# A change to a kernel

A Trainium2 kernel in raw Bass for eight cores. Each change is traced through the code before it is run; then its result is given, and at the end why.

## The inputs

From the reference program:

~~~python
D_MODEL = 1024
BATCH = 2
SEQ = 8192
DEPTH = 1
HEAD_DIM = 128
ATT_HEADS = 4
DILATED_PAIRS = ((128, 1), (512, 4), (2048, 16))
N_DIL_GROUPS = len(DILATED_PAIRS)
Q_W = N_DIL_GROUPS * ATT_HEADS * HEAD_DIM
KV_W = ATT_HEADS * HEAD_DIM
POOL_WINDOWS = (2, 4, 8, 16)
N_POOL_GROUPS = len(POOL_WINDOWS)
POOL_GROUP_DIM = 128
POOL_W = N_POOL_GROUPS * POOL_GROUP_DIM
MIX_W = KV_W + POOL_W
IN_W = Q_W + 2 * KV_W + POOL_W
BLOCK = 128
ROT_DIM = HEAD_DIM // 4
ROT_HALF = ROT_DIM // 2
ROPE_THETA = 500000.0
N_MEM = 256
X_HEADS = 4
X_W = X_HEADS * HEAD_DIM
D_FF = ((8 * D_MODEL // 3 + 255) // 256) * 256
EPS = 1e-6
NEG_INF = -1e30
kernel_name = "hybrid_pool_dilated_attn_block"
def setup_inputs(seed: int = 0) -> dict:
    key = jax.random.key(seed)
    ks = jax.random.split(key, 24)
    f32 = jnp.float32
    def w(k, shape, fan_in):
        return jax.random.normal(k, shape, f32) * (fan_in ** -0.5)
    def gain(k, shape):
        return 1.0 + 0.02 * jax.random.normal(k, shape, f32)
    x = jax.random.normal(ks[0], (BATCH, SEQ, D_MODEL), f32)
    mem = jax.random.normal(ks[1], (BATCH, N_MEM, D_MODEL), f32)
    offset = jax.random.randint(ks[2], (BATCH, 1), 0, 4096, dtype=jnp.int32)
    positions = jnp.arange(SEQ, dtype=jnp.int32)[None, :] + offset
    return {
        "x": x,
        "mem": mem,
        "positions": positions,
        "mix_norm_g": gain(ks[3], (DEPTH, D_MODEL)),
        "w_in": w(ks[4], (DEPTH, D_MODEL, IN_W), D_MODEL),
        "q_norm_g": gain(ks[5], (DEPTH, HEAD_DIM)),
        "k_norm_g": gain(ks[6], (DEPTH, HEAD_DIM)),
        "pool_w": w(ks[7], (DEPTH, N_POOL_GROUPS, POOL_GROUP_DIM, POOL_GROUP_DIM), POOL_GROUP_DIM),
        "pool_scale": gain(ks[8], (DEPTH, POOL_W)),
        "w_out": w(ks[9], (DEPTH, MIX_W, D_MODEL), MIX_W),
        "cross_norm_g": gain(ks[10], (DEPTH, D_MODEL)),
        "mem_norm_g": gain(ks[11], (DEPTH, D_MODEL)),
        "w_cq": w(ks[12], (DEPTH, D_MODEL, X_W), D_MODEL),
        "w_ckv": w(ks[13], (DEPTH, D_MODEL, 2 * X_W), D_MODEL),
        "cq_norm_g": gain(ks[14], (DEPTH, HEAD_DIM)),
        "ck_norm_g": gain(ks[15], (DEPTH, HEAD_DIM)),
        "w_co": w(ks[16], (DEPTH, X_W, D_MODEL), X_W),
        "ffn_norm_g": gain(ks[17], (DEPTH, D_MODEL)),
        "w_gate_up": w(ks[18], (DEPTH, D_MODEL, 2 * D_FF), D_MODEL),
        "w_down": w(ks[19], (DEPTH, D_FF, D_MODEL), D_FF),
    }
~~~

## The kernel

This version passes the check below. Parts that the changes do not touch are left out, as marked.

~~~python
import contextlib
import numpy as np
import concourse.bass as bass
import concourse.mybir as mybir
from concourse.bass_utils import run_bass_kernel_spmd
F32 = mybir.dt.float32
BF16 = mybir.dt.bfloat16
I32 = mybir.dt.int32
AF = mybir.ActivationFunctionType
ALU = mybir.AluOpType
EPOCH = 12000
NDMASEM = {"sp": 20, "pool": 6, "act": 8, "pe": 1, "dve": 1}
N_CORES = 8
TOK = 2048
HALO = 2048
D = 1024
DFF = 2816
PI = float(np.pi)
DBG = {}
class Op:
    __slots__ = ("eng", "emit", "deps", "needs_inc", "is_dma", "sem", "val", "prev_val", "idx", "cost", "nbytes", "pred", "succ",
                 "left", "ready", "start", "end")
# ... lines 23 to 39 left out
class Prog:
    ENGS = ("pe", "act", "dve", "pool", "sp")
    WINDOW = 160
    DMA_WINDOW = 40
    def __init__(self, nc):
        self.nc = nc
        self.streams = {e: [] for e in self.ENGS}
        self.ops = []
        self.last_w = {}
        self.readers = {}
# ... lines 50 to 54 left out
        after = [k[1] for k in writes if isinstance(k, tuple) and k[0] == "~"]
# ... lines 56 to 86 left out
    def op(self, eng, emit, reads=(), writes=(), cost=0.5):
        return self._add(eng, emit, reads, writes, False, cost)
    def dma(self, eng, emit, reads=(), writes=(), nbytes=0):
        o = self._add(eng, emit, reads, writes, True, 0.8 if eng == "pool" else 0.45, nbytes)
        o.needs_inc = True
        return o
    def order(self):
        SEM, DMA_LAT, BW, SHARE = 0.12, 2.0, 240e3, {"pool": 90e3, "hw": 190e3}
# ... lines 95 to 143 left out
    def finalize_and_emit(self, final_wait_ops):
# ... lines 145 to 151 left out
        with contextlib.ExitStack() as es:
            eng_sems = {}
            for e in self.ENGS:
                ne = max(1, -(-n_inc[e] // EPOCH))
                eng_sems[e] = [es.enter_context(nc.semaphore(f"s_{e}_{i}")) for i in range(ne)]
            dma_sems = {}
            for e in self.ENGS:
                dma_sems[e] = [es.enter_context(nc.semaphore(f"d_{e}_{i}")) for i in range(NDMASEM[e])]
# ... lines 160 to 207 left out
            with nc.Block() as block:
                @block.tensor
                def _(eh):
                    run_stream("pe", eh)
                @block.scalar
                def _(eh):
                    run_stream("act", eh)
                @block.vector
                def _(eh):
                    run_stream("dve", eh)
                @block.gpsimd
                def _(eh):
                    run_stream("pool", eh)
                @block.sync
                def _(eh):
                    run_stream("sp", eh)
            self.stats = stats
ARENA_BYTES = 207 * 1024
KB = 1024
C_CROSS, C_MEM, C_FFN, C_CQ, C_CK, C_MIX = 0, 8, 16, 24, 25, 26
C_CQS, C_EPS, C_HPI = 34, 35, 36
C_POS, C_INVF, C_ID, NCOL = 40, 72, 88, 216
SC = float(128.0 ** -0.5)
EPSV = 1e-6
def build_program():
    nc = bass.Bass("TRN2", target_bir_lowering=False)
    dt = lambda name, shape, dtp, kind="ExternalInput": nc.dram_tensor(name, shape, dtp, kind=kind).ap()
    xt_d = dt("xt", [32, 128, 1024], F32)
    xs_d = dt("xs", [32, 128, 1024], F32)
    xr_d = dt("xr", [4, 128, 4096], F32)
    mem_d = dt("memt", [128, 2048], F32)
    cols_d = dt("cols", [128, NCOL], F32)
    gain_d = dt("gains", [128, 256], F32)
    bm_d = dt("bm", [128, 1152], F32)
    mask_d = dt("masks", [128, 256 + 1024 + 4096], F32)
    w_in_d = dt("w_in_t", [6, 2, 128, 2048], F32)
    w_out_d = dt("w_out_t", [128, 8192], F32)
    w_cq_d = dt("w_cq_t", [128, 4096], F32)
    w_ckv_d = dt("w_ckv_t", [128, 8192], F32)
    w_co_d = dt("w_co_t", [128, 4096], F32)
    w_gu_d = dt("w_gu_t", [11, 128, 4096], F32)
    w_d_d = dt("w_d_t", [4, 128, 22 * 256], F32)
    pw_d = dt("pool_w_t", [128, 512], F32)
    psc_d = dt("pool_s_b", [128, 512], F32)
    outT = dt("outT", [D, TOK], F32, "ExternalOutput")
    v_dram = dt("v_scr", [4, 2 * TOK, 128], BF16, "Internal")
    es = contextlib.ExitStack()
    with es:
        arena = es.enter_context(nc.sbuf_tensor("arena", [128, ARENA_BYTES // 4], F32))
        psall = es.enter_context(nc.psum_tensor("psall", [128, 8 * 512], F32))
        psb = [psall[:, i * 512:(i + 1) * 512] for i in range(8)]
        P = Prog(nc)
        def view(off, nelem, dtp):
            off = int(round(off * KB)) if isinstance(off, float) else off
            sz = 2 if dtp == BF16 else 4
            assert off % 32 == 0, off
            nb = nelem * sz
            assert nb % 4 == 0 and off + nb <= ARENA_BYTES, (off, nb)
            v = arena[:, off // 4:(off + nb) // 4]
            if dtp != F32:
                v = v.bitcast(dtp)
            return v
        def ap2(v, p0, npart, col0, dims):
            pstride = v.ap[0][0]
            return bass.AP(v.tensor, v.offset + p0 * pstride + col0, [[pstride, npart]] + [list(d) for d in dims])
        def size(a):
            n = 1
            for d in list(a.ap)[1:]:
                n *= d[1]
            return n
        def nbytes(a):
            n = 4 if a.dtype != BF16 else 2
            for d in list(a.ap):
                n *= d[1]
            return n
        def MM(out, lhsT, rhs, start, stop, r, w):
            P.op("pe", lambda e: e.matmul(out, lhsT=lhsT, rhs=rhs, start=start, stop=stop), r, w, max(0.056, 0.003 + size(out) / 2400))
        def TR(out, in_, r, w):
            P.op("pe", lambda e: e.transpose(out=out, in_=in_, identity=ident), r, w, 0.057)
        def ACT(out, in_, func, r, w, bias=None, scale=None, acc=None):
            kw = {} if acc is None else {"accum_out": acc}
            if bias is not None:
                kw["bias"] = bias
            if scale is not None:
                kw["scale"] = scale
            P.op("act", lambda e: e.activation(out=out, in_=in_, func=func, **kw), r, w, 0.18 + 0.00085 * size(out))
        def dcost(eng, n, per):
            return 0.15 + 0.0021 * n if eng == "pool" else 0.13 + n * per
        def TT(eng, out, in0, in1, op, r, w):
            per = 0.00053 if out.dtype == BF16 and in0.dtype == BF16 and in1.dtype == BF16 else 0.00105
            P.op(eng, lambda e: e.tensor_tensor(out=out, in0=in0, in1=in1, op=op), r, w, dcost(eng, size(out), per))
        def TS(eng, out, in0, s1, s2, op0, op1, r, w):
            c = dcost(eng, size(out), 0.0007)
            if op1 is None:
                P.op(eng, lambda e: e.tensor_scalar(out=out, in0=in0, scalar1=s1, scalar2=None, op0=op0), r, w, c)
            else:
                P.op(eng, lambda e: e.tensor_scalar(out=out, in0=in0, scalar1=s1, scalar2=s2, op0=op0, op1=op1), r, w, c)
        def STT(out, in0, scalar, in1, op0, op1, r, w, acc=None):
            kw = {} if acc is None else {"accum_out": acc}
            P.op("dve", lambda e: e.scalar_tensor_tensor(out=out, in0=in0, scalar=scalar, in1=in1, op0=op0, op1=op1, **kw), r, w,
                 dcost("dve", size(out), 0.00105) + (0.1 if acc is not None else 0.0))
        def RED(out, in_, r, w):
            P.op("dve", lambda e: e.tensor_reduce(out=out, in_=in_, axis=mybir.AxisListType.X, op=ALU.add), r, w,
                 dcost("dve", size(in_), 0.00105))
        def CP(eng, out, in_, r, w):
            if eng == "act":
                ACT(out, in_, AF.Copy, r, w)
            else:
                P.op(eng, lambda e: e.tensor_copy(out=out, in_=in_), r, w, dcost(eng, size(out), 0.0009))
        def MEMSET(eng, out, val, w):
            P.op(eng, lambda e: e.memset(out, val), (), w, 0.2)
        def DMA(q, out, in_, r, w, **kw):
            return P.dma(q, lambda e: e.dma_start(out=out, in_=in_, **kw), r, w, nbytes(in_))
        def WLOAD(out, in_, w, r=()):
            return P.dma("pool", lambda e: e.dma_start(out=out, in_=in_, max_dma_last_dim=4096), r, w, nbytes(in_))
        cols = view(0, C_POS, F32)
        cload = view(12 * KB, NCOL, F32)
        ident = view(256, 128, BF16)
# ... lines 326 to 331 left out
        SS = view(6 * KB, 1024, F32)
        poolw = view(10 * KB, 512, BF16)
        stat = view(11 * KB, 256, F32)
        pooled = view(12 * KB, 4 * 2048, BF16)
        SLAB = [28 * KB + h * 20 * KB for h in range(4)]
        KT = [view(SLAB[h], 4096, BF16) for h in range(4)]
        QT = [[view(SLAB[h] + 8 * KB + g * 4 * KB, 2048, BF16) for g in range(3)] for h in range(4)]
        wch = [view(108 * KB + c * 8 * KB, 4096, BF16) for c in range(6)]
        xb = [view(156 * KB + i * 8 * KB, 4096, BF16) for i in range(3)]
        Z = 181 * KB + 256
        qs = [view(Z + i * 2 * KB, 1024, BF16) for i in range(3)]
        rt1 = [view(Z + 6 * KB + i * 2 * KB, 256, F32) for i in range(2)]
        rt2 = [view(Z + 7 * KB + i * 2 * KB, 256, F32) for i in range(2)]
        vst = [view(Z + 10 * KB + i * KB if i < 4 else SLAB[0] + 12 * KB + i * KB, 512, BF16) for i in range(8)]
        ust = [view(Z + 14 * KB + i * KB, 512, BF16) for i in range(3)]
        dst = [view(Z + 17 * KB + i * KB, 512, BF16) for i in range(2)]
        sqb1 = [view(Z + 19 * KB + i * KB, 512, BF16) for i in range(2)]
        junkD = view(Z + 21 * KB, 128, BF16)
        mk16 = view(202 * KB + 512, 256, BF16)
        mk4 = view(203 * KB, 1024, BF16)
        mk1_0 = view(205 * KB, 1024, BF16)
        wst = [view(SLAB[i] + 8 * KB, 2048, F32) for i in range(4)]
        def over(keys):
            return [("~", k) for k in keys]
        def col(i, p0=0, n=128):
            return cols[p0:p0 + n, i:i + 1]
        CONSTS = ["cols"]
        def xs(T, kc):
            b = T // 4
            return xb[(b + 2) % 3][:, (T % 4) * 1024 + kc * 128:(T % 4) * 1024 + kc * 128 + 128]
        def load_w(c, hf, r=()):
            n = 2 * load_w.order.index(c) + hf
            i = n % 4
            DMA("sp", wst[i], w_in_d[c, hf], list(r), [("ws", i)])
            return i
        load_w.order = [0, 1, 3, 4, 5, 2]
        def scale_w(c, hf, engs):
            i = (2 * load_w.order.index(c) + hf) % 4
            for k in range(4):
                kc = hf * 4 + k
                out = wch[c][:, kc * 512:(kc + 1) * 512]
                in_ = wst[i][:, k * 512:(k + 1) * 512]
                e = engs[k % len(engs)]
                if e == "act":
                    ACT(out, in_, AF.Copy, [("ws", i), "cols"], [("w", c, kc)], scale=col(C_MIX + kc))
                else:
                    TS(e, out, in_, col(C_MIX + kc), None, ALU.mult, None, [("ws", i), "cols"], [("w", c, kc)])
        def load_x(T0, n, r=()):
            b = T0 // 4
            o = xb[(b + 2) % 3][:, (T0 % 4) * 1024:(T0 % 4 + n) * 1024].rearrange("p (t c) -> p t c", t=n)
            DMA("pool", o, xt_d[T0:T0 + n].rearrange("t p c -> p t c"), list(r),
                [("x", T0 + t) for t in range(n)] + [("~", ("x", T0 + t - 12)) for t in range(n)])
        posi = cload[:, C_POS:C_POS + 32].bitcast(I32)
        posf = view(21 * KB, 32, F32)
        invf = cload[:, C_INVF:C_INVF + 16]
        psc = view(22 * KB, 512, F32)
        pwf = view(24 * KB, 512, F32)
        DMA("sp", cload, cols_d, (), ["cload"])
        load_w(0, 0)
        load_x(0, 1)
        load_w(0, 1)
        load_x(1, 1)
        DMA("act", view(1 * KB, 256, F32), gain_d, (), ["gains0"])
        load_x(2, 1)
        load_x(3, 1)
        load_w(1, 0, r=[("ws", 0)])
        load_w(1, 1, r=[("ws", 1)])
        load_x(4, 2)
        load_x(6, 2)
        MEMSET("dve", ones, 1.0, ["ones"])
        CP("dve", cols, cload[:, 0:C_POS], ["cload"], ["cols", "eps"])
        CP("dve", ident, cload[:, C_ID:C_ID + 128], ["cload"], ["ident"])
        ang = view(13 * KB, 512, F32)
        kf = view(15 * KB, 512, F32)
# ... lines 406 to 411 left out
        RND = 12582912.0
# ... lines 413 to 428 left out
        def st(base, i, n=1):
            return stat[:, base + i:base + i + n]
        bankc = {"n": 0}
        pend = {}
        def at(slot, f):
            pend.setdefault(slot, []).append(f)
        def run_slot(slot):
            for f in pend.pop(slot, ()):
                f()
        NB = 5
        def unit(T, c):
            bk = bankc["n"] % NB
            bankc["n"] += 1
            for kc in range(8):
                MM(psb[bk], xs(T, kc), wch[c][:, kc * 512:(kc + 1) * 512], kc == 0, kc == 7,
                   [("x", T), ("w", c, kc)], [("ps", bk)])
            return bk
        ROW0 = 18
        rowb = [view(SLAB[i + 1] + 16 * KB, 1024, F32) for i in range(3)] + [view(202 * KB + 512, 1024, F32)]
        def row_i(T):
            return T % 3 if T < 20 else 3
        def load_row(T):
            DMA("sp", rowb[row_i(T)], xs_d[T], (), [("xrow", row_i(T))])
        def gunit(T):
            i = T % 8
            if T < ROW0:
                for kc in range(8):
                    MM(psb[7][:, 0:128], xs(T, kc), xs(T, kc), kc == 0, kc == 7, [("x", T)], [("ps", 7)])
                STT(junkD, psb[7][:, 0:128], 1.0 / D, ident, ALU.mult, ALU.mult, [("ps", 7), "ident"], [("s0", i)], acc=st(S0, i))
            else:
                j = row_i(T)
                ACT(rowb[j], rowb[j], AF.Square, [("xrow", j)], [("xrow", j), ("s0", i)], scale=float(D) ** -0.5, acc=st(S0, i))
            TS("dve", st(EP, i), st(S0, i), 128 * EPSV, 128 * EPSV * EPSV, ALU.mult, ALU.add, [("s0", i)], [("ep", i)])
            ACT(st(RR, i), st(S0, i), AF.Ln, [("s0", i), "eps"], [("rr", i)], bias=col(C_EPS))
            ACT(st(RR, i), st(RR, i), AF.Exp, [("rr", i)], [("rr", i)], scale=-0.5)
        qcnt = {"n": 0, "t": 0, "tr": 0, "c": 0}
        def qk_norm(slot, bk, j):
            n = qcnt["c"]
            qcnt["c"] += 1
            si, bi = qcnt["n"] % 4, n % 2
            def f():
                ACT(sqb1[bi], psb[bk], AF.Square, [("ps", bk)], [("sqb", bi)])
                RED(st(SQ, si * 8 + j * 4, 4), sqb1[bi].rearrange("p (h d) -> p h d", h=4), [("sqb", bi)], [("ssq", si, j)])
            at(slot + 1, f)
        def qk_pair(slot, T, items):
            p = qcnt["n"]
            qcnt["n"] += 1
# ... lines 476 to 480 left out
            def lnexp():
                a = st(RQ, si * 8, nh)
                ACT(a, st(SQ, si * 8, nh), AF.Ln, [("ssq", si, j) for j in range(len(items))] + [("ep", ti)], [("rq", si)],
                    bias=st(EP, ti))
                ACT(a, a, AF.Exp, [("rq", si)], [("rq", si)], scale=-0.5)
            def stts(j):
                bk, kind, g = items[j]
                gn = gq if kind == "q" else gk
                for h in range(4):
                    STT(q_[:, j * 512 + h * 128:j * 512 + (h + 1) * 128], psb[bk][:, h * 128:(h + 1) * 128],
                        st(RQ, si * 8 + j * 4 + h), gn, ALU.mult, ALU.mult, [("ps", bk), ("rq", si), "gains"], [("qs", qi, j, h)])
# ... lines 492 to 506 left out
            def trs():
                b = 5 + qcnt["tr"] % 2
                qcnt["tr"] += 1
                pb = psb[b].bitcast(BF16)
                for h in range(nh):
                    TR(pb[:, h * 128:(h + 1) * 128], q_[:, h * 128:(h + 1) * 128], [("qs", qi, h // 4, h % 4), "ident"], [("ps", b)])
                for j, (_, kind, g) in enumerate(items):
                    if j == 1 and T < 31:
                        at(slot + 6, lambda j=j: evac(j, b))
                    else:
                        evac(j, b)
# ... lines 518 to 533 left out
            at(slot + 2, rope)
            at(slot + 5, trs)
        def v_post(slot, T, bk):
            i = T % 8 if T < 16 else T % 4
            def f():
                ACT(vst[i], psb[bk], AF.Copy, [("ps", bk), ("rr", T % 8)], [("vst", i)], scale=st(RR, T % 8))
                DMA("act", v_dram[:, T * 128:(T + 1) * 128, :].rearrange("h t d -> t h d"),
                    vst[i].rearrange("p (h d) -> p h d", h=4), [("vst", i)], [("vd", T)])
            at(slot + 1, f)
        def u_post(slot, T, bk):
            i = T % 3
            def f():
                ACT(ust[i], psb[bk], AF.Copy, [("ps", bk), ("rr", T % 8)], [("ust", i)], scale=st(RR, T % 8))
            at(slot + 1, f)
            if T < 16:
                return
            def conv():
                first = T == 16
                ip = (T - 1) % 3
                for g in range(4):
                    o = psb[7][:, g * 128:(g + 1) * 128]
                    MM(o, ust[i][:, g * 128:(g + 1) * 128], Bm[:, (512 if first else 0) + g * 128:(512 if first else 0) + (g + 1) * 128],
                       True, False, [("ust", i), "Bm"], [("ps", 7)])
                    MM(ap2(psb[7], 0, 128, g * 128, [[8, 16]]), ust[ip][:, g * 128:(g + 1) * 128], Bedge[:, g * 16:(g + 1) * 16],
                       False, not first, [("ust", ip), "Bedge"], [("ps", 7)])
                    if first:
                        MM(ap2(psb[7], 0, 128, g * 128, [[8, 16]]), ust[i][:, g * 128:(g + 1) * 128], Bedge[:, 64 + g * 16:64 + (g + 1) * 16],
                           False, True, [("ust", i), "Bedge"], [("ps", 7)])
                CP("act", dst[T % 2], psb[7], [("ps", 7)], [("dst", T % 2)])
            def pmm():
                for g in range(4):
                    MM(psb[7][:, g * 128:(g + 1) * 128], poolw[:, g * 128:(g + 1) * 128], dst[T % 2][:, g * 128:(g + 1) * 128],
                       True, True, ["poolw", ("dst", T % 2)], [("ps", 7)])
                o = ap2(pooled, 0, 128, (T - 16) * 8, [[2048, 4], [128, 16], [1, 8]])
                old = ["ang", "ang2", "kf", "cload", "posf", "psc", "pwf"] if T == 16 else []
                ACT(o, ap2(psb[7], 0, 128, 0, [[128, 4], [8, 16], [1, 8]]), AF.Copy, [("ps", 7)], [("pooled", T - 16)] + old)
            at(slot + 2, conv)
            at(slot + 3, pmm)
        seq = [("k", t) for t in range(4)] + [("v", t) for t in range(4)]
        seq += [u for t in range(4, 16) for u in (("k", t), ("v", t))]
        seq += [u for t in range(16, 20) for u in (("v", t), ("k", t))]
        seq += [u for t in range(16, 20) for u in (("q0", t), ("q1", t))]
        seq += [("q2", t) for t in range(16, 20)] + [("u", t) for t in range(15, 20)]
        for t in range(20, 32):
            seq += [("v", t), ("q0", t), ("q1", t), ("q2", t), ("kq", t)] + ([("u", t)] if t < 28 else [])
        seq += [("u", t) for t in range(28, 32)]
        chunk = {"k": 0, "kq": 0, "v": 1, "u": 2, "q0": 3, "q1": 4, "q2": 5}
        both = ["dve", "act"]
        mixed = ["act", "dve", "act", "pool"]
        todo = {("v", 0): [lambda: scale_w(1, 0, both), lambda: scale_w(1, 1, both)],
                ("v", 1): [lambda: load_x(8, 2)], ("v", 3): [lambda: load_x(10, 2)], ("k", 6): [lambda: load_x(12, 4)], ("k", 9): [lambda: load_x(16, 4)],
                ("k", 8): [lambda: load_w(3, 0, r=[("x", 11)]), lambda: load_w(3, 1, r=[("x", 11)])],
                ("k", 11): [lambda: load_w(4, 0), lambda: load_w(4, 1)],
                ("k", 12): [lambda: scale_w(3, 0, mixed)], ("k", 13): [lambda: scale_w(3, 1, mixed)],
                ("k", 14): [lambda: load_w(5, 0), lambda: load_w(5, 1), lambda: DMA("sp", psc, psc_d, (), ["psc"]),
                            lambda: DMA("sp", pwf, pw_d, (), ["pwf"])],
                ("k", 16): [lambda: scale_w(4, 0, both), lambda: scale_w(4, 1, both), lambda: load_w(2, 0), lambda: load_w(2, 1)],
                ("v", 18): [lambda: scale_w(5, 0, mixed), lambda: scale_w(5, 1, mixed),
                            lambda: TT("dve", poolw, pwf, psc, ALU.mult, ["pwf", "psc"], ["poolw"])],
                ("q0", 16): [lambda: load_x(20, 4), lambda: WLOAD(view(2 * KB, 1024, BF16), bm_d[:, 0:1024], ["Bm"]),
                             lambda: WLOAD(Bedge, bm_d[:, 1024:1152], ["Bedge"]),
                             lambda: scale_w(2, 0, both), lambda: scale_w(2, 1, both)],
                ("v", 20): [lambda: load_x(24, 4)],
                ("v", 31): [lambda: WLOAD(view(202 * KB + 512, 2304, BF16), mask_d[:, 0:2304], ["mk16", "mk4", ("mk1", 0)] + over([("xrow", 3)]))],
                ("v", 24): [lambda: load_x(28, 4)], ("v", 29): [lambda: load_v(0, 0)]}
        VB = [164 * KB, 124 * KB]
        wkeys = lambda cs: [("w", c, kc) for c in cs for kc in range(8)]
        vb_old = [[("x", T) for T in range(20, 28)], wkeys([2, 3, 4])]
        v16 = [view(VB[i], 4096, BF16) for i in range(2)]
        v4 = [view(VB[i] + 8 * KB, 2560, BF16) for i in range(2)]
        v1 = [view(VB[i] + 13 * KB, 17 * 128, BF16) for i in range(2)]
# ... lines 605 to 609 left out
        stage1_small = [("qs", i, j, h) for i in range(3) for j in range(2) for h in range(4)] + [("rt1", i) for i in range(2)] + [("rt2", i) for i in range(2)] + \
                       [("vst", i) for i in range(4)] + [("ust", i) for i in range(3)]
        def load_v(h, part=None, r=()):
            i = h % 2
            old = over(vb_old[i]) if h < 2 else []
            vd = v_dram[h]
            dep = {0: range(28), 1: range(28, 32), None: range(32)}[part]
            allv = [("vd", T) for T in dep] + list(r)
            o16 = v16[i].rearrange("p (a c) -> p a c", a=2)
            s16 = vd.rearrange("(a p r) d -> p a (r d)", a=2, r=16)
            o4, s4 = v4[i].rearrange("p (a c) -> p a c", a=5), vd[1536:4096].rearrange("(a p r) d -> p a (r d)", a=5, r=4)
            o1, s1 = v1[i].rearrange("p (a c) -> p a c", a=17), vd[1920:4096].rearrange("(a p) d -> p a d", a=17)
            if part is None:
                DMA("sp", o16, s16, allv, [("v16", i)] + old)
                DMA("sp", o4, s4, allv, [("v4", i)] + old)
                DMA("sp", o1, s1, allv, [("v1", i)] + old)
            elif part == 0:
                DMA("sp", o16[:, 0:1, :], s16[:, 0:1, :], allv, [("v16a", i)] + old)
                DMA("sp", o16[0:96, 1:2, :], s16[0:96, 1:2, :], allv, [("v16b", i)] + old)
                DMA("sp", o4[:, 0:4, :], s4[:, 0:4, :], allv, [("v4a", i)] + old)
                DMA("sp", o1[:, 0:13, :], s1[:, 0:13, :], allv, [("v1a", i)] + old)
            else:
                DMA("sp", o16[96:128, 1:2, :], s16[96:128, 1:2, :], allv + [("v16a", i), ("v16b", i)], [("v16", i)] + old)
                DMA("sp", o4[:, 4:5, :], s4[:, 4:5, :], allv + [("v4a", i)], [("v4", i)] + old)
                DMA("sp", o1[:, 13:17, :], s1[:, 13:17, :], allv + [("v1a", i)], [("v1", i)] + old)
        slot = 0
        seen = set()
        held = {}
        for kind, T in seq:
# ... lines 639 to 666 left out
        def late_loads():
            WLOAD(view(142 * KB, 3072, BF16), mask_d[:, 2304:5376], [("mk1", i) for i in (1, 2, 3)] + [("~", k) for k in wkeys([4, 5])])
            load_v(1, r=[("mk1", 1)])
        def wout_loads():
            for i in range(2):
                WLOAD(wout[:, i * 4096:(i + 1) * 4096], w_out_d[:, i * 4096:(i + 1) * 4096], [("wout", i)] + over(stage1_small),
                      r=[("v16", 1)])
# ... lines 674 to 730 left out
        def PV_stage(u):
# ... lines 732 to 740 left out
            for n_, (pc, n, _, _, vt, (oc, od)) in enumerate(its):
                o = ap2(psb[nb_], 0, 128, oc, od)
                MM(o, vt, pt[:, pc:pc + n], first and n_ == 0, g == 0 and n_ == len(its) - 1, [vkey, ("pt", pi)], [("ps", nb_)])
            if g == 2:
                dens = [(ap2(pt, 0, 128, hf * 128, [[256, 4], [1, 128]]), 0, [[1, 512]]) for hf in range(2)]
            elif g == 1:
                dens = [(pt[:, 512:1024], 0, [[64, 2], [128, 4], [1, 64]]), (pt[:, 0:256], 32, [[128, 4], [1, 64]]),
# ... lines 748 to 750 left out
                        (pt[:, 960:1024], 0, [[120, 2], [128, 4], [1, 8]])]
            for n_, (mv, oc, od) in enumerate(dens):
                MM(ap2(psb[db_], 0, 128, oc, od), ones, mv, first and n_ == 0, g == 0 and n_ == len(dens) - 1,
                   ["ones", ("pt", pi)], [("ps", db_)])
        def fin(c):
            h, r4 = c // 4, c % 4
            nb_, db_ = 4 + c % 2, 6 + c % 2
            rd = rdt[c % 2]
            old = [("~", k) for k in (wkeys([5]) if c == 0 else
                                      [("ust", i) for i in range(3)] + [("dst", i) for i in range(2)] if c == 1 else [])]
            ACT(rd, psb[db_], AF.Ln, [("ps", db_)], [("rd", c % 2)] + old)
            ACT(rd, rd, AF.Exp, [("rd", c % 2)], [("rd", c % 2)], scale=-1.0)
            TT("dve", attnT[:, h * 2048 + r4 * 512:h * 2048 + (r4 + 1) * 512], psb[nb_], rd, ALU.mult,
               [("ps", nb_), ("rd", c % 2)], [("attnT", h, r4)] + ([("~", k) for k in wkeys([0, 1])] if c == 0 else []))
        hT = view(28 * KB, 4 * 4096, F32)
        slabkeys = lambda h: [("KT", h, T) for T in range(32)] + [("QT", h, g, j) for g in range(3) for j in range(16)]
        def load_h(tb):
            old = {0: [0], 1: [0, 1], 2: [1, 2], 3: [2, 3]}[tb]
            DMA("sp", hT[:, tb * 4096:(tb + 1) * 4096], xr_d[tb], (),
                [("hT", oc, tb) for oc in range(8)] + over(k for s in old for k in slabkeys(s)) + over(["memf"] if tb == 2 else []))
        vkeys = lambda i: [("v16", i), ("v4", i), ("v1", i)]
        memf = view(60 * KB, 8 * 256, F32)
# ... lines 773 to 775 left out
        LAG = 2
        n_u = len(units)
        for u in range(n_u + LAG):
            run_slot(slot)
            slot += 1
            if u < n_u:
                S_stage(u)
            v = u - LAG
            if v >= 0:
# ... lines 785 to 792 left out
                if r4 == 3 and g == 0:
# ... lines 794 to 797 left out
                    if h == 2:
                        DMA("sp", memf, mem_d, (), ["memf"] + over(slabkeys(1)))
                        for i in range(2):
                            WLOAD(wckv[:, i * 4096:(i + 1) * 4096], w_ckv_d[:, i * 4096:(i + 1) * 4096],
                                  [("wckv", i)] + over(vkeys(0)))
                        load_h(1)
                    if h == 3:
                        WLOAD(wcq, w_cq_d, ["wcq"] + over(slabkeys(3)))
                        load_h(3)
                        WLOAD(wco, w_co_d, ["wco"] + over(slabkeys(3)))
        while pend:
            run_slot(min(pend))
# ... lines 810 to 816 left out
        kcT = view(202 * KB, 4 * 256, BF16)
        vc = view(204 * KB, 2 * 512, BF16)
        sqb = [view(2 * KB + i * KB, 512, BF16) for i in range(2)]
        sdr = view(10 * KB, 512, F32)
        Pc = [view(156 * KB + i * 2 * KB, 1024, BF16) for i in range(2)]
        rdn = view(160 * KB, 512, F32)
        hnh = view(108 * KB, 8 * 1024, BF16)
        old_rsq = over(["SS0", "SS1"])
        old_rsf = [old_rsq, over([("pt", i) for i in range(4)] + [("sg", 1)]),
                   over([("sqb", i) for i in range(2)] + [("dst", i) for i in range(2)]),
                   over([("rd", 1), ("sg", 0)] + stage1_small)]
        old_rsd = over(["cosT"])
        old_sq = over(["Bm"])
        old_sdr = over(["poolw"] + [(n_, i) for n_ in ("s0", "ep", "rr") for i in range(8)] +
                       [("rq", i) for i in range(4)] + [("ssq", i, j) for i in range(4) for j in range(2)])
        old_hn = [over(vkeys(1)), over(vkeys(1))]
        old_q = over(vkeys(1) + [("mk1", i) for i in (1, 2, 3)])
        old_oc = over(["memn", ("rd", 0)] + [("mk1", i) for i in (1, 2, 3)])
        SUMB, NUMB, DENB = 3, 6, 7
        def hv(oc, tb):
            return hT[:, tb * 4096 + oc * 512: tb * 4096 + (oc + 1) * 512]
        def mix_src(kc, tb):
            if kc < 4:
                return attnT[:, kc * TOK + tb * 512: kc * TOK + tb * 512 + 512], [("attnT", kc, tb)]
            return pooled[:, (kc - 4) * TOK + tb * 512:(kc - 4) * TOK + tb * 512 + 512], [("pooled", j) for j in range(16)]
        def rms_steps(src, srckey, dst, dstkey, gcol0, bank, width=512, extra=()):
            sq, sc = [], []
            A, B_, C_, E_ = [rsf[i][:, 0:width] for i in range(4)]
            on_act, on_pool = [0, 2, 4, 6, 7], [1, 3, 5]
            def act_sq(n):
                kc = on_act[n]
                if n == 0:
                    ACT(A, src(kc), AF.Square, [srckey(kc)], [("rsf", 0)] + old_rsf[0])
                else:
                    ACT(B_, src(kc), AF.Square, [srckey(kc)], [("rsf", 1)] + old_rsf[1])
                    TT("dve", A, A, B_, ALU.add, [("rsf", 0), ("rsf", 1)], [("rsf", 0)])
            def pool_sq(n):
                kc = on_pool[n]
                if n == 0:
                    TT("pool", C_, src(kc), src(kc), ALU.mult, [srckey(kc)], [("rsf", 2)] + old_rsf[2])
                else:
                    TT("pool", E_, src(kc), src(kc), ALU.mult, [srckey(kc)], [("rsf", 3)] + old_rsf[3])
                    TT("pool", C_, C_, E_, ALU.add, [("rsf", 2), ("rsf", 3)], [("rsf", 2)])
            for n in range(5):
                def f(n=n):
                    act_sq(n)
                    if n < 3:
                        pool_sq(n)
                sq.append(f)
            def m_():
                TT("dve", rsq[:, 0:width], A, C_, ALU.add, [("rsf", 0), ("rsf", 2)], ["rsq"] + old_rsq)
                MM(psb[bank][:, 0:width], ones, rsq[:, 0:width], True, True, ["rsq", "ones"], [("ps", bank)])
            for kc in range(8):
                def h_(kc=kc):
                    STT(dst(kc), src(kc), col(gcol0 + kc), rsd[:, 0:width], ALU.mult, ALU.mult,
                        [srckey(kc), "rsd", "cols"], [dstkey(kc)] + list(extra))
                sc.append(h_)
            def g_():
                d = rsd[:, 0:width]
                ACT(d, psb[bank][:, 0:width], AF.Ln, [("ps", bank), "eps"], ["rsd"] + old_rsd, bias=col(C_EPS), scale=1.0 / D)
                ACT(d, d, AF.Exp, ["rsd"], ["rsd"], scale=-0.5)
            return sq + [m_, g_] + sc
        ub = {"n": 0}
        def ubank():
            ub["n"] += 1
            return (ub["n"] - 1) % 3
        def O_units(tb):
            def f(oc):
                bank = ubank()
                for kc in range(8):
                    src, skeys = mix_src(kc, tb)
                    MM(psb[bank], wout[:, kc * 1024 + oc * 128: kc * 1024 + oc * 128 + 128], src, kc == 0, kc == 7,
                       [("wout", kc // 4)] + skeys, [("ps", bank)])
                TT("dve", hv(oc, tb), psb[bank], hv(oc, tb), ALU.add, [("ps", bank), ("hT", oc, tb)], [("hT", oc, tb)])
            return [lambda oc=oc: f(oc) for oc in range(8)]
        def C_units(tb):
            oct_ = ocT[tb % 2]
            def f(oc):
                bank = ubank()
                for kc in range(4):
                    MM(psb[bank], wco[:, kc * 1024 + oc * 128: kc * 1024 + oc * 128 + 128], oct_[:, kc * 512:(kc + 1) * 512],
                       kc == 0, kc == 3, ["wco", ("ocT", kc, tb % 2)], [("ps", bank)])
                TT("dve", hv(oc, tb), psb[bank], hv(oc, tb), ALU.add, [("ps", bank), ("hT", oc, tb)], [("hT", oc, tb)])
            return [lambda oc=oc: f(oc) for oc in range(8)]
        def R_steps(tb):
            h_ = hn[tb % 2]
            return rms_steps(lambda kc: hv(kc, tb), lambda kc: ("hT", kc, tb), lambda kc: h_[:, kc * 512:(kc + 1) * 512],
                             lambda kc: ("hn", kc, tb % 2), C_CROSS, SUMB, extra=old_hn[tb % 2])
        def F_steps(tb, bank):
            t2 = tb % 2
            return rms_steps(lambda kc: hv(kc, tb), lambda kc: ("hT", kc, tb),
                             lambda kc: hnh[:, kc * 1024 + t2 * 512: kc * 1024 + t2 * 512 + 512],
                             lambda kc: ("hnh", kc, t2), C_FFN, bank,
                             extra=over(("attnT", h, r) for h in range(4) for r in range(4)) if tb < 2 else ())
        def norm_tail(bank, w, gcol, gkey, out, outkeys, i):
            sb = psb[DENB][:, 0:w]
            MM(sb, ones, sqb[i][:, 0:w], True, True, [("sq", i), "ones"], [("ps", DENB)])
            d = sdr[:, 0:w]
            ACT(d, sb, AF.Ln, [("ps", DENB), "eps"], ["sdr"] + old_sdr, bias=col(C_EPS), scale=1.0 / 128)
            ACT(d, d, AF.Exp, ["sdr"], ["sdr"], scale=-0.5)
            STT(out, psb[bank][:, 0:w], col(gcol), d, ALU.mult, ALU.mult, [("ps", bank), "sdr", gkey], outkeys)
        sqn = {"n": 0}
        def sq_of(bank, w):
            i = sqn["n"] % 2
            sqn["n"] += 1
            ACT(sqb[i][:, 0:w], psb[bank][:, 0:w], AF.Square, [("ps", bank)], [("sq", i)] + old_sq)
            return i
# ... lines 924 to 926 left out
            def a(hh):
                bank = ubank()
                for kc in range(8):
                    MM(psb[bank], wcq[:, kc * 512 + hh * 128: kc * 512 + hh * 128 + 128], h_[:, kc * 512:(kc + 1) * 512],
                       kc == 0, kc == 7, ["wcq", ("hn", kc, tb % 2)], [("ps", bank)])
                held[hh] = (bank, sq_of(bank, 512))
            def b(hh):
                bank, i = held[hh]
                norm_tail(bank, 512, C_CQS, "cqs", q_[:, hh * 512:(hh + 1) * 512], [("qcT", hh, tb % 2)] + old_q, i)
# ... lines 936 to 938 left out
            def a(hh):
                for mt in range(2):
                    MM(psb[4 + mt], kcT[:, hh * 256 + mt * 128: hh * 256 + mt * 128 + 128], q_[:, hh * 512:(hh + 1) * 512], True, True,
                       [("kcT", hh), ("qcT", hh, tb % 2)], [("ps", 4 + mt)])
                ACT(Pc[hh % 2], psall[:, 4 * 512:6 * 512], AF.Exp, [("ps", 4), ("ps", 5)], [("pc", hh % 2)] + over(("pt", i) for i in range(4)))
            def b(hh):
                pc, pk = Pc[hh % 2], ("pc", hh % 2)
                for mt in range(2):
                    MM(psb[NUMB], vc[:, mt * 512 + hh * 128: mt * 512 + hh * 128 + 128], pc[:, mt * 512:(mt + 1) * 512], mt == 0, mt == 1,
                       [("vc", mt), pk], [("ps", NUMB)])
                for mt in range(2):
                    MM(psb[DENB], ones, pc[:, mt * 512:(mt + 1) * 512], mt == 0, mt == 1, ["ones", pk], [("ps", DENB)])
                ACT(rdn, psb[DENB], AF.Ln, [("ps", DENB)], ["rdn"] + over(("pt", i) for i in range(4)))
                ACT(rdn, rdn, AF.Exp, ["rdn"], ["rdn"], scale=-1.0)
                TT("dve", o_[:, hh * 512:(hh + 1) * 512], psb[NUMB], rdn, ALU.mult, [("ps", NUMB), "rdn"],
                   [("ocT", hh, tb % 2)] + old_oc)
# ... lines 955 to 961 left out
        def mem_norm_steps():
            return rms_steps(lambda kc: memf[:, kc * 256:(kc + 1) * 256], lambda kc: "memf", lambda kc: memn[:, kc * 256:(kc + 1) * 256],
                             lambda kc: "memn", C_MEM, SUMB, width=256,
                             extra=over(wkeys([5])))
        def mem_kv_steps():
            held = {}
            def a(hh):
                bank = ubank()
                for kc in range(8):
                    MM(psb[bank][:, 0:256], wckv[:, kc * 1024 + hh * 128: kc * 1024 + hh * 128 + 128], memn[:, kc * 256:(kc + 1) * 256],
                       kc == 0, kc == 7, [("wckv", kc // 4), "memn"], [("ps", bank)])
                held[hh] = (bank, sq_of(bank, 256))
            def b(hh):
                bank, i = held[hh]
                norm_tail(bank, 256, C_CK, "cols", kcT[:, hh * 256:(hh + 1) * 256], [("kcT", hh)] + over(["mk16", "mk4"]), i)
            def v(mt):
                bank = ubank()
                for kc in range(8):
                    MM(psb[bank], memn[:, kc * 256 + mt * 128: kc * 256 + mt * 128 + 128], wckv[:, kc * 1024 + 512: kc * 1024 + 1024],
                       kc == 0, kc == 7, [("wckv", kc // 4), "memn"], [("ps", bank)])
                CP("act", vc[:, mt * 512:(mt + 1) * 512], psb[bank], [("ps", bank)], [("vc", mt)] + over(["mk4", ("mk1", 0)]))
# ... lines 983 to 1018 left out
        def issue_load(k):
            kind, half, idx = tasks[k]
            wi = tbuf[k]
            if kind == "gu":
                WLOAD(wgu[wi], w_gu_d[idx], [("wgu", wi)] + over(("pooled", j) for j in range(16)))
            else:
                WLOAD(wdn[wi], w_d_d[idx], [("wdn", wi)] + over([("hn", kc, i) for kc in range(8) for i in range(2)] if wi == 0 else
                                                               ["wcq", "wco"]))
        issued = set()
        def issue_once(k):
            if k not in issued and k < len(tasks):
                issued.add(k)
                issue_load(k)
# ... lines 1032 to 1042 left out
        def popn(n, lst):
            for _ in range(n):
                if lst:
                    lst.pop(0)()
# ... lines 1047 to 1100 left out
def _tile_w(w, ncols_group):
    K, N = w.shape
    kc = K // 128
    ng = N // ncols_group
    t = w.reshape(kc, 128, ng, ncols_group).transpose(2, 1, 0, 3).reshape(ng, 128, kc * ncols_group)
    return np.ascontiguousarray(t)
def _order(n):
    return np.arange(n).reshape(n // 16, 4, 4).transpose(2, 1, 0).reshape(n)
def _tables(first):
# ... lines 1110 to 1129 left out
    def ok(qrel):
        d = qrel[None, :] - k
        return ((d >= 0) & (d <= 128)).astype(f32)
# ... lines 1133 to 1137 left out
    for kt in range(5):
        n = np.arange(64) if 1 <= kt <= 3 else (np.arange(32) + 32 if kt == 0 else np.arange(32))
        q = (4 * n[None, :] + mm).reshape(-1)
        m4[:, place[kt]:place[kt] + q.size] = ok(q) * (halo if kt == 0 else f32(1.0))
    m1 = np.zeros((128, 4096), f32)
    for r4 in range(4):
        for kt in range(17):
            n = np.arange(16) if 1 <= kt <= 15 else (np.arange(8) + 8 if kt == 0 else np.arange(8))
            q = (16 * n[None, :] + r4 + 4 * mm).reshape(-1)
            if kt % 2:
                pc = (kt // 2) * 64
# ... lines 1149 to 1155 left out
    return bm, np.concatenate([m16, m4, m1], axis=1)
_NC_CACHE = {}
def kernel(x, mem, positions, mix_norm_g, w_in, q_norm_g, k_norm_g, pool_w, pool_scale, w_out,
           cross_norm_g, mem_norm_g, w_cq, w_ckv, cq_norm_g, ck_norm_g, w_co, ffn_norm_g, w_gate_up, w_down):
    f32 = np.float32
    x = np.asarray(x, f32)
    mem = np.asarray(mem, f32)
    positions = np.asarray(positions, np.int32)
    B, S, _ = x.shape
    cpb = S // TOK
    w_in0 = np.asarray(w_in, f32)[0]
    order = [(1536, 2048), (2048, 2560), (2560, 3072), (0, 512), (512, 1024), (1024, 1536)]
    w_in_t = np.ascontiguousarray(np.stack([_tile_w(w_in0[:, a:b], 512)[0].reshape(128, 2, 2048).transpose(1, 0, 2) for a, b in order]))
    w_out_t = _tile_w(np.asarray(w_out, f32)[0], 1024)[0]
    w_cq_t = _tile_w(np.asarray(w_cq, f32)[0], 512)[0]
    w_ckv_t = _tile_w(np.asarray(w_ckv, f32)[0], 1024)[0]
    w_co_t = _tile_w(np.asarray(w_co, f32)[0], 1024)[0]
    wgu = np.asarray(w_gate_up, f32)[0]
    gate_t = _tile_w(wgu[:, :DFF], 256)
    up_t = _tile_w(wgu[:, DFF:], 256)
    w_gu_t = np.ascontiguousarray(
        np.concatenate([gate_t.reshape(11, 128, 8, 256), up_t.reshape(11, 128, 8, 256)], axis=3).reshape(11, 128, 4096))
    w_d_t = _tile_w(np.asarray(w_down, f32)[0], 256)
    pool_w_t = np.ascontiguousarray(np.asarray(pool_w, f32)[0].transpose(1, 0, 2).reshape(128, 512))
    pool_s_b = np.ascontiguousarray(np.repeat(np.asarray(pool_scale, f32).reshape(1, 512), 128, axis=0))
    cols = np.zeros((128, NCOL), f32)
    def colmat(v):
        v = np.asarray(v, f32).reshape(-1)
        return v.reshape(-1, 128).T
    cols[:, C_MIX:C_MIX + 8] = colmat(mix_norm_g)
    cols[:, C_CROSS:C_CROSS + 8] = colmat(cross_norm_g)
    cols[:, C_MEM:C_MEM + 8] = colmat(mem_norm_g)
    cols[:, C_FFN:C_FFN + 8] = colmat(ffn_norm_g)
    cols[:, C_CQ] = np.asarray(cq_norm_g, f32).reshape(-1)
    cols[:, C_CK] = np.asarray(ck_norm_g, f32).reshape(-1)
    gains = np.concatenate([np.repeat(np.asarray(k_norm_g, f32).reshape(1, 128), 128, axis=0),
                            np.repeat(np.asarray(q_norm_g, f32).reshape(1, 128), 128, axis=0)], axis=1)
    inv_freq = (500000.0 ** (-np.arange(0, 32, 2, dtype=np.float32) / np.float32(32))).astype(f32)
    cols[:, C_EPS] = EPSV
    cols[:, C_HPI] = PI / 2
    cols[:, C_INVF:C_INVF + 16] = inv_freq[None, :]
    cols[:, C_ID:C_ID + 128] = np.eye(128, dtype=f32)
    tabs = {True: _tables(True), False: _tables(False)}
    in_maps = []
    for c in range(N_CORES):
# ... lines 1201 to 1208 left out
        pp[HALO:] = positions[b, s0:s0 + TOK]
        xt = np.ascontiguousarray(xa.reshape(32, 128, 8, 128).transpose(0, 3, 2, 1).reshape(32, 128, 1024))
        xr = np.ascontiguousarray(xa[HALO:][_order(TOK)].reshape(4, 512, 8, 128).transpose(0, 3, 2, 1).reshape(4, 128, 4096))
        memt = np.ascontiguousarray(mem[b].reshape(256, 8, 128).transpose(2, 1, 0).reshape(128, 2048))
        bm, masks = tabs[s0 == 0]
        ccols = cols.copy()
        ccols[:, C_POS:C_POS + 32] = np.ascontiguousarray(pp.reshape(32, 128).T).view(f32)
        in_maps.append({
            "xt": xt, "xs": np.ascontiguousarray(xa.reshape(32, 128, 1024)), "xr": xr, "memt": memt, "cols": ccols, "gains": gains, "bm": bm, "masks": masks,
            "w_in_t": w_in_t, "w_out_t": w_out_t, "w_cq_t": w_cq_t, "w_ckv_t": w_ckv_t, "w_co_t": w_co_t,
            "w_gu_t": w_gu_t, "w_d_t": w_d_t, "pool_w_t": pool_w_t, "pool_s_b": pool_s_b,
        })
    if "nc" not in _NC_CACHE:
        _NC_CACHE["nc"] = build_program()
    nc = _NC_CACHE["nc"]
    res = run_bass_kernel_spmd(nc, in_maps, core_ids=list(range(N_CORES)))
    DBG["res"] = res
    out = np.empty((B, S, D), f32)
    for c in range(N_CORES):
# ... lines 1228 to 1232 left out
~~~

## The check

Each version is built for the chip and then run in the instruction-level simulator with its race detector on. The run must end, and the outputs must be finite and agree with the reference within bounds. A version can fail by a data race, a semaphore race, a deadlock, NaN or inf, wrong values, a read of memory that it has not written, or a refusal by the build. The simulator fills memory that was never written with NaN and refuses most reads of bytes that still belong to an earlier tile. The race detector takes semaphore waits and drains, with what follows from them, as order. Queue order serves between TensorE's matmuls and transposes, except in the row-tile case below; on another engine it does not order a compute instruction's write after an earlier compute instruction's read, whatever the distance. It also counts as data races, when nothing orders them, two engines on one PSUM bank and 32-partition quadrant, reads included; two matmuls from different row tiles of one tiling mode into one bank and quadrant; and two Pool instructions in which different Q7 cores both read or both write the same 16 partitions, the cores being counted from each operand's start partition. A wait on an engine's compute instruction covers its earlier compute instructions. Most reads of SBUF or PSUM bytes last written under another tensor's name are refused, padding included.

## Change 1, to the kernel above

~~~diff
--- before.py
+++ after.py
@@ -240,13 +240,14 @@
     gain_d = dt("gains", [128, 256], F32)
     bm_d = dt("bm", [128, 1152], F32)
     mask_d = dt("masks", [128, 256 + 1024 + 4096], F32)
-    w_in_d = dt("w_in_t", [6, 2, 128, 2048], F32)
+    w_in_d = dt("w_in_t", [5, 2, 128, 2048], F32)
     w_out_d = dt("w_out_t", [128, 8192], F32)
     w_cq_d = dt("w_cq_t", [128, 4096], F32)
     w_ckv_d = dt("w_ckv_t", [128, 8192], F32)
     w_co_d = dt("w_co_t", [128, 4096], F32)
     w_gu_d = dt("w_gu_t", [11, 128, 4096], F32)
     w_d_d = dt("w_d_t", [4, 128, 22 * 256], F32)
+    w_ut_d = dt("w_u_t", [128, 4096], F32)
     pw_d = dt("pool_w_t", [128, 512], F32)
     psc_d = dt("pool_s_b", [128, 512], F32)
     outT = dt("outT", [D, TOK], F32, "ExternalOutput")
@@ -344,7 +345,6 @@
         rt2 = [view(Z + 7 * KB + i * 2 * KB, 256, F32) for i in range(2)]
         vst = [view(Z + 10 * KB + i * KB if i < 4 else SLAB[0] + 12 * KB + i * KB, 512, BF16) for i in range(8)]
         ust = [view(Z + 14 * KB + i * KB, 512, BF16) for i in range(3)]
-        dst = [view(Z + 17 * KB + i * KB, 512, BF16) for i in range(2)]
         sqb1 = [view(Z + 19 * KB + i * KB, 512, BF16) for i in range(2)]
         junkD = view(Z + 21 * KB, 128, BF16)
         mk16 = view(202 * KB + 512, 256, BF16)
@@ -362,7 +362,7 @@
         def load_w(c, hf, r=()):
             n = 2 * load_w.order.index(c) + hf
             i = n % 4
-            DMA("sp", wst[i], w_in_d[c, hf], list(r), [("ws", i)])
+            DMA("sp", wst[i], w_in_d[c - (c > 2), hf], list(r), [("ws", i)])
             return i
         load_w.order = [0, 1, 3, 4, 5, 2]
         def scale_w(c, hf, engs):
@@ -376,6 +376,18 @@
                     ACT(out, in_, AF.Copy, [("ws", i), "cols"], [("w", c, kc)], scale=col(C_MIX + kc))
                 else:
                     TS(e, out, in_, col(C_MIX + kc), None, ALU.mult, None, [("ws", i), "cols"], [("w", c, kc)])
+        w_ut = view(SLAB[2] + 8 * KB, 4096, BF16)
+        def fold_u(kc, e):
+            bk = bankc["n"] % NB
+            bankc["n"] += 1
+            for g in range(4):
+                MM(psb[bk][:, g * 128:(g + 1) * 128], w_ut[:, g * 1024 + kc * 128:g * 1024 + (kc + 1) * 128],
+                   poolw[:, g * 128:(g + 1) * 128], g == 0, g == 3, [("ws", 2), "poolw"], [("ps", bk)])
+            out = wch[2][:, kc * 512:(kc + 1) * 512]
+            if e == "act":
+                ACT(out, psb[bk], AF.Copy, [("ps", bk), "cols"], [("w", 2, kc)], scale=col(C_MIX + kc))
+            else:
+                TS(e, out, psb[bk], col(C_MIX + kc), None, ALU.mult, None, [("ps", bk), "cols"], [("w", 2, kc)])
         def load_x(T0, n, r=()):
             b = T0 // 4
             o = xb[(b + 2) % 3][:, (T0 % 4) * 1024:(T0 % 4 + n) * 1024].rearrange("p (t c) -> p t c", t=n)
@@ -559,16 +571,10 @@
                     if first:
                         MM(ap2(psb[7], 0, 128, g * 128, [[8, 16]]), ust[i][:, g * 128:(g + 1) * 128], Bedge[:, 64 + g * 16:64 + (g + 1) * 16],
                            False, True, [("ust", i), "Bedge"], [("ps", 7)])
-                CP("act", dst[T % 2], psb[7], [("ps", 7)], [("dst", T % 2)])
-            def pmm():
-                for g in range(4):
-                    MM(psb[7][:, g * 128:(g + 1) * 128], poolw[:, g * 128:(g + 1) * 128], dst[T % 2][:, g * 128:(g + 1) * 128],
-                       True, True, ["poolw", ("dst", T % 2)], [("ps", 7)])
                 o = ap2(pooled, 0, 128, (T - 16) * 8, [[2048, 4], [128, 16], [1, 8]])
                 old = ["ang", "ang2", "kf", "cload", "posf", "psc", "pwf"] if T == 16 else []
                 ACT(o, ap2(psb[7], 0, 128, 0, [[128, 4], [8, 16], [1, 8]]), AF.Copy, [("ps", 7)], [("pooled", T - 16)] + old)
             at(slot + 2, conv)
-            at(slot + 3, pmm)
         seq = [("k", t) for t in range(4)] + [("v", t) for t in range(4)]
         seq += [u for t in range(4, 16) for u in (("k", t), ("v", t))]
         seq += [u for t in range(16, 20) for u in (("v", t), ("k", t))]
@@ -587,12 +593,14 @@
                 ("k", 12): [lambda: scale_w(3, 0, mixed)], ("k", 13): [lambda: scale_w(3, 1, mixed)],
                 ("k", 14): [lambda: load_w(5, 0), lambda: load_w(5, 1), lambda: DMA("sp", psc, psc_d, (), ["psc"]),
                             lambda: DMA("sp", pwf, pw_d, (), ["pwf"])],
-                ("k", 16): [lambda: scale_w(4, 0, both), lambda: scale_w(4, 1, both), lambda: load_w(2, 0), lambda: load_w(2, 1)],
+                ("k", 16): [lambda: scale_w(4, 0, both), lambda: scale_w(4, 1, both)],
+                ("k", 17): [lambda: WLOAD(w_ut, w_ut_d, [("ws", 2)])],
                 ("v", 18): [lambda: scale_w(5, 0, mixed), lambda: scale_w(5, 1, mixed),
                             lambda: TT("dve", poolw, pwf, psc, ALU.mult, ["pwf", "psc"], ["poolw"])],
                 ("q0", 16): [lambda: load_x(20, 4), lambda: WLOAD(view(2 * KB, 1024, BF16), bm_d[:, 0:1024], ["Bm"]),
                              lambda: WLOAD(Bedge, bm_d[:, 1024:1152], ["Bedge"]),
-                             lambda: scale_w(2, 0, both), lambda: scale_w(2, 1, both)],
+                             ],
+                ("q2", 16): [lambda: [fold_u(kc, both[kc % 2]) for kc in range(8)]],
                 ("v", 20): [lambda: load_x(24, 4)],
                 ("v", 31): [lambda: WLOAD(view(202 * KB + 512, 2304, BF16), mask_d[:, 0:2304], ["mk16", "mk4", ("mk1", 0)] + over([("xrow", 3)]))],
                 ("v", 24): [lambda: load_x(28, 4)], ("v", 29): [lambda: load_v(0, 0)]}
@@ -757,7 +765,7 @@
             nb_, db_ = 4 + c % 2, 6 + c % 2
             rd = rdt[c % 2]
             old = [("~", k) for k in (wkeys([5]) if c == 0 else
-                                      [("ust", i) for i in range(3)] + [("dst", i) for i in range(2)] if c == 1 else [])]
+                                      [("ust", i) for i in range(3)] if c == 1 else [])]
             ACT(rd, psb[db_], AF.Ln, [("ps", db_)], [("rd", c % 2)] + old)
             ACT(rd, rd, AF.Exp, [("rd", c % 2)], [("rd", c % 2)], scale=-1.0)
             TT("dve", attnT[:, h * 2048 + r4 * 512:h * 2048 + (r4 + 1) * 512], psb[nb_], rd, ALU.mult,
@@ -823,7 +831,7 @@
         hnh = view(108 * KB, 8 * 1024, BF16)
         old_rsq = over(["SS0", "SS1"])
         old_rsf = [old_rsq, over([("pt", i) for i in range(4)] + [("sg", 1)]),
-                   over([("sqb", i) for i in range(2)] + [("dst", i) for i in range(2)]),
+                   over([("sqb", i) for i in range(2)]),
                    over([("rd", 1), ("sg", 0)] + stage1_small)]
         old_rsd = over(["cosT"])
         old_sq = over(["Bm"])
@@ -1164,8 +1172,9 @@
     B, S, _ = x.shape
     cpb = S // TOK
     w_in0 = np.asarray(w_in, f32)[0]
-    order = [(1536, 2048), (2048, 2560), (2560, 3072), (0, 512), (512, 1024), (1024, 1536)]
+    order = [(1536, 2048), (2048, 2560), (0, 512), (512, 1024), (1024, 1536)]
     w_in_t = np.ascontiguousarray(np.stack([_tile_w(w_in0[:, a:b], 512)[0].reshape(128, 2, 2048).transpose(1, 0, 2) for a, b in order]))
+    w_u_t = np.ascontiguousarray(w_in0[:, 2560:3072].reshape(1024, 4, 128).transpose(2, 1, 0).reshape(128, 4096))
     w_out_t = _tile_w(np.asarray(w_out, f32)[0], 1024)[0]
     w_cq_t = _tile_w(np.asarray(w_cq, f32)[0], 512)[0]
     w_ckv_t = _tile_w(np.asarray(w_ckv, f32)[0], 1024)[0]
@@ -1215,7 +1224,7 @@
         ccols[:, C_POS:C_POS + 32] = np.ascontiguousarray(pp.reshape(32, 128).T).view(f32)
         in_maps.append({
             "xt": xt, "xs": np.ascontiguousarray(xa.reshape(32, 128, 1024)), "xr": xr, "memt": memt, "cols": ccols, "gains": gains, "bm": bm, "masks": masks,
-            "w_in_t": w_in_t, "w_out_t": w_out_t, "w_cq_t": w_cq_t, "w_ckv_t": w_ckv_t, "w_co_t": w_co_t,
+            "w_in_t": w_in_t, "w_u_t": w_u_t, "w_out_t": w_out_t, "w_cq_t": w_cq_t, "w_ckv_t": w_ckv_t, "w_co_t": w_co_t,
             "w_gu_t": w_gu_t, "w_d_t": w_d_t, "pool_w_t": pool_w_t, "pool_s_b": pool_s_b,
         })
     if "nc" not in _NC_CACHE:
~~~

### Trace

1. The hunks, in order.
   - `w_in_d` shrinks to five chunks, and `w_u_t` [128, 4096] is a new DRAM input.
   - `dst` (two 1 KiB views at Z+17 KiB) is removed.
   - `load_w` indexes `c - (c > 2)`.
   - `w_ut = view(SLAB[2] + 8 * KB, 4096, BF16)` and `fold_u` are new. `fold_u` takes a rotating bank out of five, reads `("ws", 2)` and `"poolw"`, and writes `("w", 2, kc)`.
   - `conv` now evacuates bank 7 straight to `pooled`; `pmm` and its slot+3 go.
   - The `todo` table drops `load_w(2, *)` and `scale_w(2, *)`. It adds a `WLOAD` of `w_ut` at `("k", 17)` and eight folds at `("q2", 16)`.
   - Two `over` lists lose the `dst` keys.
   - The host builds `w_u_t` and drops chunk 2 from `order`.

2. Host indexing. `order` now holds k, v, q0, q1, q2. `load_w` is still called with 0, 1, 3, 4, 5, which gives rows 0, 1, 2, 3, 4. All five rows exist and each is the intended one.

3. Is the fold algebra right? `w_in0[:, 2560:3072].reshape(1024, 4, 128).transpose(2, 1, 0)` gives [channel, g, d_model]. The slice `g*1024 + kc*128` used as lhsT is [channel, 128 rows of d_model]. With rhs `poolw[:, g*128:...]` the output is [d_model rows, group outputs], which is the layout of `wch[2]`. The row gain `col(C_MIX + kc)` is per partition. Pooling over tokens is linear and acts alike on every channel of one group, so it commutes with the channel matrix. Values agree apart from rounding.

4. The four matmuls of one bank use `g == 0, g == 3`. Only the first has start. By the Trainium skill's PSUM page, `first_mm` clears the written bits of the whole bank over the written quadrants, and a later matmul overwrites where the bit is clear. The four column ranges are disjoint, so nothing is added by mistake.

5. Operand legality. `WLOAD` goes to the Pool queue and casts F32 to BF16, which the DMA page allows on SWDGE. `w_ut` is 4096 × 2 = 8192 bytes, exactly `wst[2]`. PE reads BF16 from SBUF; ACT and DVE read the fp32 bank and write SBUF. `poolw` is written by the DVE `TT` at `("v", 18)`, before the folds, and is listed as a read.

6. Does the load overwrite staging still in use? Chunk 4 has order index 3, so its halves use n = 6, 7, slots 2, 3. `scale_w(4, 0, both)` reads `("ws", 2)` at `("k", 16)`; the `WLOAD` at `("k", 17)` writes that key. Chunk 5 uses slots 0, 1. The key covers the write after the read.

7. Who else owns the bytes of `w_ut`? `QT[2][0]` starts at SLAB[2]+8 KiB and is 4 KiB; `QT[2][1]` starts at SLAB[2]+12 KiB and is 4 KiB. Together they are exactly the 8 KiB of `w_ut`: groups 0 and 1 of `w_ut` lie in `QT[2][0]`, groups 2 and 3 in `QT[2][1]`. `rowb[1]` begins at +16 KiB and does not touch it. The question is whether q0 or q1 results arrive before the folds have read.

8. Run the slots. Let `("q0", 16)` be slot s. The sequence then gives q1 16 at s+1, q0 17 and q1 17 at s+2 and s+3, q0 18 and q1 18 at s+4 and s+5, q0 19 and q1 19 at s+6 and s+7, and q2 16 at s+8. The lines that call `qk_pair` are left out. With five banks a q0 result cannot be held past its fifth following unit, so the pair for T = 16 is naturally formed at s+1.
   - `at(slot + 5, trs)` puts its transposes at s+6.
   - `evac(0, b)` runs there, and `at(slot + 6, ...)` puts `evac(1, b)` at s+7.
   - T = 17 follows at s+8 and s+9.
   So the T = 16 evacuations, into the q views of head 2 for g = 0 and g = 1, are issued before the folds of s+8. The body of `evac` is left out, but `slabkeys` shows `("QT", h, g, j)` as its keys.

9. Does a line order those writes against the fold reads? The fold matmul lists reads `[("ws", 2), "poolw"]` and write `("ps", bk)`. No `QT` key is among them. Even if `evac` carries a `("~", ("ws", 2))` entry, that would only put it after the load and the readers issued by then, namely `scale_w(4, 0)`. In the version before, `scale_w(2, *)` stood at slot s, six slots before the first evacuation. Now the readers come after it.

10. Could a bank wait order them by transitivity? Todo must run before its unit, since `("v", 0)` scales chunk 1 that `unit` reads. So fold kc = 0 takes the next bank, last used by the unit of s+3 (q1 17). Its readers belong to the `qk_norm` of s+4 and the rope group of s+5, both before the evacuations at s+6 and s+7. Later folds wait on later readers, which may cover more, but kc = 0 has no printed wait that reaches `evac`. The next transposes into the same bank of 5 and 6 (T = 18) would wait on the T = 16 evacuation, but they are issued at s+10. The PE read and the evacuating engine's write of head-2 bytes are therefore unordered. The column layout inside `QT` is in left-out lines; each 128-token tile must land somewhere in those two 4 KiB views.

11. If an unseen wait did order them, the folds would read q values where W_u belongs, a finite wrong result. Either way the region is broken.

12. A second place: the eight folds in slot s+8 go round all five banks. Are older units fully read by then? The pair of T = 19 is formed at s+7 and `at(slot + 2, rope)` lies at s+9. If `stts` is called there (the call is left out), it is issued after the folds wrote those banks and no longer reads the q results of T = 19. That would be tracked by keys, hence wrong values rather than a race.

13. The `conv` hunk. Bank 7 is read by the same ACT engine under the key `("ps", 7)`; `old` for T = 16 still names psc and pwf, whose reader `TT` precedes. Removing `pmm` leaves no reader of `dst` in the printed lines, and nothing else is printed as living at Z+17..19 KiB in that phase. This part closes on `[("ps", 7)]`.

14. Weighing. The main fault is the aliasing of `w_ut` with `QT[2][0]` and `QT[2][1]`, with reads moved to q2 16, after q0/q1 evacuations have begun. An unordered PE read against the evacuation write is expected to be met first, as a data race. Wrong values, from clobbered weights and possibly from reused banks, are the alternative if waits happen to order everything.

Verdict before the run: it fails with a data race (chance of passing: 5 in 100).

### Result

The version failed with a data race.

~~~text
RaceCondition: Single-core race (core 0)
WRITE(arena) without proper synchronization with prior op READ(arena) which is PE instruction #617, but this WRITE is only synchronized with PE instructions through #608.
Prior Instruction I-788 :  PE Matmult out=[dt.float32@psall_set+1536:[[4096, 128], [1, 128]]] in=[dt.bfloat16@arena_set+5120:[[105984, 128], [1, 128]], dt.bfloat16@arena_set+38912:[[105984, 128], [1, 128]]] start_tensor_calc=True stop_tensor_calc=False tile_size=(128, 128) tile_position=(0, 0)  update:S[s_pe_0]++1
Current Instruction I-6766 : ACT Activation out=[dt.bfloat16@arena_set+18432:[[105984, 128], [10240, 4], [128, 16], [1, 8]]] in=[dt.bfloat16@psall_set+5120:[[8192, 128], [128, 4], [1, 16], [16, 8]], 0, 1, 0] func=ActivationFunctionType.Copy  update:S[s_act_0]++1
~~~

## Trying a fix

Step 9 found it: ACT I-6766's third 10240-element step, from 18432, reaches 38912, `w_ut`'s start, read by PE #617; its wait covers #608. `w_ut` needs idle bytes: 13 to 21 KiB, released by the table keys. Step 12's slip: banks rotate under held q results; bank 7 holds none.

~~~diff
--- before.py
+++ after.py
@@ -377,11 +377,10 @@
                 else:
                     TS(e, out, in_, col(C_MIX + kc), None, ALU.mult, None, [("ws", i), "cols"], [("w", c, kc)])
-        w_ut = view(SLAB[2] + 8 * KB, 4096, BF16)
+        w_ut = view(13 * KB, 4096, BF16)
         def fold_u(kc, e):
-            bk = bankc["n"] % NB
-            bankc["n"] += 1
+            bk = 7
             for g in range(4):
                 MM(psb[bk][:, g * 128:(g + 1) * 128], w_ut[:, g * 1024 + kc * 128:g * 1024 + (kc + 1) * 128],
-                   poolw[:, g * 128:(g + 1) * 128], g == 0, g == 3, [("ws", 2), "poolw"], [("ps", bk)])
+                   poolw[:, g * 128:(g + 1) * 128], g == 0, g == 3, ["wut", "poolw"], [("ps", bk)])
             out = wch[2][:, kc * 512:(kc + 1) * 512]
             if e == "act":
@@ -573,5 +572,5 @@
                            False, True, [("ust", i), "Bedge"], [("ps", 7)])
                 o = ap2(pooled, 0, 128, (T - 16) * 8, [[2048, 4], [128, 16], [1, 8]])
-                old = ["ang", "ang2", "kf", "cload", "posf", "psc", "pwf"] if T == 16 else []
+                old = ["ang", "ang2", "kf", "cload", "posf", "psc", "pwf", "wut"] if T == 16 else []
                 ACT(o, ap2(psb[7], 0, 128, 0, [[128, 4], [8, 16], [1, 8]]), AF.Copy, [("ps", 7)], [("pooled", T - 16)] + old)
             at(slot + 2, conv)
@@ -595,5 +594,5 @@
                             lambda: DMA("sp", pwf, pw_d, (), ["pwf"])],
                 ("k", 16): [lambda: scale_w(4, 0, both), lambda: scale_w(4, 1, both)],
-                ("k", 17): [lambda: WLOAD(w_ut, w_ut_d, [("ws", 2)])],
+                ("k", 17): [lambda: WLOAD(w_ut, w_ut_d, ["wut"] + over(["ang", "ang2", "kf", "cload", "posf"]))],
                 ("v", 18): [lambda: scale_w(5, 0, mixed), lambda: scale_w(5, 1, mixed),
                             lambda: TT("dve", poolw, pwf, psc, ALU.mult, ["pwf", "psc"], ["poolw"])],
~~~

The 8 KiB from 13 KiB end where `posf` begins, below `psc` and `pwf`. The load waits for the table keys, and the first `pooled` write waits for the folds through "wut". Bank 7 is filled and read inside one fold, after the Gram products and before `conv`. The risk is a left-out table temporary in those bytes without one of the listed keys; the list that releases `pooled` makes that unlikely. The bounds on rounding remain. Chance of passing: 85 in 100.

The patched version passed the check.

The run confirms that the race is gone and the values stay within bounds; the patched version was not run on a chip. The patch cures the fault and keeps the fold. It gives up bank rotation: each fold waits for the previous evacuation of bank 7. The "cload" and "posf" keys order more than needed. So does "wut" in `old`: the `u` unit of tile 16 reads all eight `("w", 2, kc)`, so its `pooled` write already comes after the folds. The place of `ang2`, the `gunit` calls and step 12's held results were guesses at left-out lines. No run tested the move of `w_ut` alone or bank 7 alone. The address 38912 is two steps of 10240 past 18432, so it starts the third of the four blocks that the write covers, not a third step.

## Why change 1 failed

The deciding rule comes from the code's own bookkeeping: `fold_u` declares `("ws", 2)` and `"poolw"`, and an order between engines follows from declared keys, so a `QT` write issued before the folds owes them nothing, even if it carries a `ws` key. Before the change, `scale_w(2, ...)` read the staging ahead of the first evacuation; a key that made the evacuation wait is likely, in a left-out line.

A chip can go wrong too: the Trainium skill's architecture page calls unsynced access by independent engines a real hazard, and where the write lands first the fold multiplies q values in place of weights.

The trace in hindsight. Steps 7 and 9 decided it and hold. The result confirms step 10 as well: kc = 0 takes bank 3, since 48 units precede `("q2", 16)`, and no wait through that bank covers the fold's read.

Steps 8 and 9 rested on left-out lines for the `qk_pair` calls and `evac`; the message settles the address of the write. Step 12 guessed that `stts` runs in the rope slot. On that guess, kc = 3 and kc = 4 would take banks 1 and 2 from tile 19 (units 46 and 47, counted from 0). No run showed that fault. The patched version cannot have it, since its folds use `bk = 7`.

To carry over. When a staging buffer that aliases later results gets new readers, either place those readers in program order before the first write of the aliasing result and check that this write is ordered after them, by a key or by a chain of waits, or move the buffer to bytes whose earlier users its load waits for and whose next writer is ordered after the readers in the same way.
